# A change to a kernel

A Trainium2 kernel in raw Bass. Each change is traced through the code before it is run; then its result is given, and at the end why.

## The inputs

From the reference program:

~~~python
D_MODEL = 1024
BATCH = 1
SEQ = 256
DEPTH = 2
HEAD_DIM = 64
N_HEADS_TOTAL = D_MODEL // HEAD_DIM
N_HEADS_A = N_HEADS_TOTAL // 4
N_HEADS_B = N_HEADS_TOTAL // 4
N_HEADS_C = N_HEADS_TOTAL // 2
N_KV_C = N_HEADS_C // 4
N_IDX_HEADS = 4
IDX_DIM = HEAD_DIM
TOPK_MAX = 256
WINDOW = 128
BLOCK = 128
ROPE_THETA = 10000.0
NORM_EPS = 1e-6
MIX_WIDTH = N_HEADS_TOTAL * HEAD_DIM
D_FF = -(-8 * D_MODEL // (3 * 256)) * 256
_COLS = (N_HEADS_A * HEAD_DIM, HEAD_DIM, HEAD_DIM,
         N_IDX_HEADS * IDX_DIM, IDX_DIM, N_IDX_HEADS,
         N_HEADS_B * HEAD_DIM, N_HEADS_B * HEAD_DIM, N_HEADS_B * HEAD_DIM,
         N_HEADS_C * HEAD_DIM, N_KV_C * HEAD_DIM, N_KV_C * HEAD_DIM)
IN_COLS = sum(_COLS)
CTX_LEN = 256
GRID_W = 64
EPS = 1e-6
A_HEADS = 4
A_QK = 128
A_V = 256
A_WIDTH = A_HEADS * A_V
A_CHUNK = 64
F_BIAS_LO = 3.0
F_BIAS_HI = 6.0
B_HEADS = 8
B_QK = 64
B_V = 128
B_WIDTH = B_HEADS * B_V
B_QBLOCK = 128
ROPE_AXIS_DIM = B_QK // 2
C_GROUPS = 4
N_BRANCH = 3
def setup_inputs(seed=0):
    out = dict(first_inputs(seed))
    for name, value in second_inputs(seed + 1).items():
        if name != "x":
            out[name + "_2"] = value
    return out
def setup_inputs(seed=0):
    import zlib
    import numpy as np
    out = dict(_drawn_inputs(seed))
    spreads = {}
    factors = {'ln1': 3.11,
     'ln2': 6.24,
     'qn_a': 8.0,
     'kn_a': 8.0,
     'qn_c': 8.0,
     'kn_c': 8.0,
     'sinks': 8.0,
     'g_out': 5.735,
     'norm_w_2': 8.0,
     'b_ada_2': 3.649,
     'a_norm_w_2': 8.0,
     'q_norm_w_2': 8.0,
     'k_norm_w_2': 8.0,
     'lambda_q1_2': 8.0,
     'lambda_k1_2': 8.0,
     'lambda_q2_2': 6.339,
     'lambda_k2_2': 8.0,
     'subln_w_2': 8.0}
    for name, (base, spread) in spreads.items():
        noise = np.random.default_rng([zlib.crc32(name.encode()), seed]).standard_normal(out[name].shape)
        drawn = base * np.exp(spread * noise) if base else spread * noise
        out[name] = jnp.asarray(drawn.astype(out[name].dtype))
    for name, factor in factors.items():
        out[name] = (out[name] * factor).astype(out[name].dtype)
    return out
~~~

## The kernel

This version passes the check below. Parts that the changes do not touch are left out, as marked.

~~~python
import numpy as np
import concourse.bass as bass
from concourse import mybir
from contextlib import ExitStack
P = 128
T = 256
D = 1024
KC = D // P
DEPTH = 2
D_FF = 2816
FC = D_FF // P
BEGUN = 1
# ... lines 13 to 19 left out
FIRST_UNITS = V_UNITS + QK_UNITS + WO_UNITS + FF_UNITS + DOWN_UNITS
SECOND = [("ag", 2), ("aqk", 8), ("av", 8), ("az", 8), ("ao", 8), ("amerge", 16),
# ... lines 22 to 32 left out
BESIDE = LAYER_GROUPS
LAYER_STEPS = (2 + BESIDE) * KC, 3 * KC
BESIDE_HALVES = 2 * BESIDE * KC
BESIDE_FIRST = 2 * (LEAD + 2 * KC)
# ... lines 37 to 42 stand in the diff
HEADS = {"c0": (6, 3, 1, 4, 0), "c1": (8, 4, 2, 6, 64), "a": (10, 5, 0, 0, 128), "b": (12, 14, 3, 2, 256)}
SCORED = [(g, n) for g in ("b", "c0", "c1", "a") for n in range(2)]
SOFT = SCORED[2:]
TILES = [("c0", 0), ("b", 0), ("c0", 1), ("b", 1), ("c1", 0), ("c1", 1), ("a", 0), ("a", 1)]
# ... lines 47 to 62 left out
CONST, COMMON_W = _places([("ident", P), ("ones", P), ("heads", P)])
FIRST_CONST, FIRST_W = _places([("rot", P), ("cos", T), ("sin", T), ("causal", 2 * T), ("strict", 2 * T),
                                ("band", 2 * T)])
SECOND_CONST, SECOND_W = _places([("axrot", P), ("axcos", T), ("axsin", T), ("lower", P), ("upper", P),
# ... lines 67 to 73 left out
def constants():
    f = np.float32
    first, second = np.zeros((P, COMMON_W + FIRST_W), f), np.zeros((P, COMMON_W + SECOND_W), f)
# ... lines 77 to 112 left out
    rows, more = angle(even), angle(odd)
# ... lines 114 to 120 left out
def build(nc, stream, mods, consts, consts2, par1, par2, lam, ccols, xT, ctxT, outT):
    f32, f32r, bf16 = mybir.dt.float32, mybir.dt.float32r, mybir.dt.bfloat16
    ALU, ACT, AX = mybir.AluOpType, mybir.ActivationFunctionType, mybir.AxisListType
    PER = FIRST_UNITS
# ... lines 125 to 127 left out
    def sem(name):
        return ctx.enter_context(nc.semaphore(name))
    C = sb("C", [P, CONST_W])
    XX = sb("XX", [P, KC, 2 * T])
    with nc.sbuf_tensor("ARF", [P, 16416], f32) as ARF:
        pass
    AR = sb("AR", [P, 16416], f32r)
    WH = sb("WH", [P, 4, KC, P], f32r)
    WL = sb("WL", [P, 4, KC, P], f32r)
# ... lines 137 to 144 left out
    M2 = sb("M2", [P, DEPTH, MOD2, 2])
    A2 = sb("A2", [P, DEPTH, KC, 2])
    COL = sb("COL", [P, 64])
    EPSC = sb("EPSC", [P, 2])
    UC = sb("UC", [P, 8, 4])
    LM = sb("LM", [P, 2 * DEPTH + 2 * DEPTH])
    LR = sb("LR", [P, 2, DEPTH])
    BC = sb("BC", [P, 2, 8])
    QN = sb("QN", [P, 3, 64])
    QV2 = M1[:, :, :].rearrange("p a b -> p (a b)")[:, 0:64]
    OC = P1[:, :, :].rearrange("p a b -> p (a b)")[:, 0:16 * KC].rearrange("p (i a b) -> p i a b", i=4, a=KC)
# ... lines 156 to 160 left out
    ident, ones, heads = const("ident"), const("ones"), const("heads")
# ... lines 162 to 195 left out
    SQ = work(7168, KC, T)
# ... lines 197 to 201 left out
    QRS, QV = work(22336, 2, 3, 4), work(22360, 2, 3, 4)
    TOP = work(22384, 2, 8)
    H2 = AR[:, 0:8192].rearrange("p (s k t) -> p s k t", s=2, k=KC)
    Y2 = AR[:, 8192:16384].rearrange("p (s k t) -> p s k t", s=2, k=KC)
    YB = work(0, KC, 2 * T)
# ... lines 207 to 209 left out
    SQ2 = work(12288, KC, 2 * T)
# ... lines 211 to 216 left out
    EBF, EBL = (work(8192, 2, 10, P, of=x) for x in (WORK, WR))
# ... lines 218 to 221 left out
    EBH = work(19456, 2, 10, P, of=WR)
# ... lines 223 to 226 left out
    NX2, RS2 = work(16384, KC, 2 * T), work(20480, 2, 2 * T)
# ... lines 228 to 237 left out
    PS = ctx.enter_context(nc.psum_tensor("PS", [P, 8, 512], f32))
# ... lines 239 to 244 left out
    unit_done = sem("unit_done")
    bank_read = [sem(f"bank_read{i}") for i in range(4)]
# ... lines 247 to 249 left out
    mod_used, group_read, mods_ready = (sem(n) for n in ("mod_used", "group_read", "mods_ready"))
    dve_chain, act_chain = sem("dve_chain"), sem("act_chain")
    cexp, cact = sem("cexp"), sem("cact")
    sq_done, sum_done, rstd_done = sem("sq_done"), sem("sum_done"), sem("rstd_done")
    sq_added, ctx_sq, ctx_added = sem("sq_added"), sem("ctx_sq"), sem("ctx_added")
    nx_done, nhi_done, norm_done = sem("nx_done"), sem("nhi_done"), sem("norm_done")
    ms_done, mr_done, rx_done, k_normed = sem("ms_done"), sem("mr_done"), sem("rx_done"), sem("k_normed")
    stats_done, qs_read, qs_done, band_done, sel_done = (
        sem(n) for n in ("stats_done", "qs_read", "qs_done", "band_done", "sel_done"))
# ... lines 259 to 262 left out
    rope_done = sem("rope_done")
    scores, masked, exped = sem("scores"), sem("masked"), sem("exped")
    turned, pt_ready, pv_done, o_read = sem("turned"), sem("pt_ready"), sem("pv_done"), sem("o_read")
    o_summed = sem("o_summed")
    bl, bq = sem("bl"), sem("bq")
# ... lines 268 to 273 stand in the diff
    qk_hi, v_hi, cm_hi, cm_done = (sem(n) for n in ("qk_hi", "v_hi", "cm_hi", "cm_done"))
    ehi, elo, heads_sq, heads_rs, heads_normed, heads_turned = (
        sem(n) for n in ("ehi", "elo", "heads_sq", "heads_rs", "heads_normed", "heads_turned"))
    nmd, decayed, weighted, num_done, post_done = (sem(n) for n in ("nmd", "decayed", "weighted", "num_done", "post_done"))
    q2_read, q2_root, q2_done, prx = (sem(n) for n in ("q2_read", "q2_root", "q2_done", "prx"))
# ... lines 279 to 281 left out
    acc_done, ahi, a_done = (sem(n) for n in ("acc_done", "ahi", "a_done"))
    pms, prs, pscaled, prot, pcos, psin, p_done = (
        sem(n) for n in ("pms", "prs", "pscaled", "prot", "pcos", "psin", "p_done"))
# ... lines 285 to 294 left out
        def wait(self):
            self.eng.wait_ge(self.s, self.n)
    def earlier(u):
        layer = (FIRST_UNITS - DOWN_UNITS + KC) // 4
        done = min(u // FIRST_UNITS, DEPTH)
        return done * layer + (u - done * FIRST_UNITS) // 4
    def evicted(eng, u):
        eng.wait_ge(bank_read[u % 4], earlier(u) + 1)
# ... lines 303 to 322 left out
    def looped(eng, base, count, step, body):
        with eng.Fori(0, count // step) as i:
            for j in range(step):
                body(i, j)
# ... lines 327 to 332 left out
    def cover(d, c, l):
        low = 2 * l
# ... lines 335 to 363 left out
        parts, last = unit_cuts(l), 8 * per_head(l) - 1
# ... lines 365 to 385 left out
    def score_runs(d, l):
        runs = []
        for (c, a), n in cells(d, l).items():
            at = score_at(c, a, l)
            if runs and runs[-1][1] + runs[-1][2] * P == at:
                runs[-1][2] += 1
            else:
# ... lines 393 to 399 stand in the diff
            moving, all_moving, ymoving = H2[:, :, :, t0:], H2, Y2[:, :, :, t0:]
# ... lines 401 to 417 stand in the diff
                else:
                    feature_unit(b, i, j, moving, n)
            for j in range(2, 8):
                qk(0, j)
            token_pair(st["av"], 0, 0, H2, 0, 4)
            pe.wait_ge(gdve, l + 1)
            pe.wait_ge(gexp, l + 1)
            for at, rows in ((0, GI), (32, TG)):
                for d in range(2):
                    for c in range(4):
                        to = at + (4 * d + c) * 4
                        last = pe.transpose(PS[:, 7, to:to + 4], rows[0:4, d, c * P:(c + 1) * P], ident[0:4, 0:4])
            last.then_inc(gturn, 1)
            for j in (2, 4, 6):
                token_pair(st["av"], 0, j, H2, 0, 4)
# ... lines 433 to 441 left out
            def head_scores(h):
                if h:
                    pe.wait_ge(weighted, 8 * l + 2 * h)
                for c in range(4):
                    a = max(2 * l, 2 * (c // 2))
                    at = score_at(c, a, l)
                    out, keys = FLAT[:, at:at + (4 - a) * P], slice(c * P, (c + 1) * P)
# ... lines 449 to 452 left out
            def numerator(e, first):
# ... lines 454 to 460 left out
                for a in range(first, first + 2):
                    bank = pair_bank(e, first, l) + a - first
                    from_ = [c for c in range(4) if (c, a) in at]
                    for i, c in enumerate(from_):
                        begin, end = i == 0, i == len(from_) - 1
                        high, low = EBH[:, d, at[c, a], :], EBL[:, d, at[c, a], :]
# ... lines 467 to 567 left out
            def score(f):
# ... lines 569 to 572 left out
                for m in range(2):
                    rows = slice(64 * m, 64 * m + 64)
# ... lines 575 to 595 left out
            def piece(x, begin, end):
# ... lines 597 to 607 left out
                if end == KC:
                    last.then_inc(unit_done, 1)
# ... lines 610 to 635 left out
            for x in range(4):
                token_pair(st["cu"], 0, 2 * x, H2, 2 * l, 4)
# ... lines 638 to 654 left out
            for i, (p, y) in enumerate(items):
# ... lines 656 to 660 left out
                    x, bank = 2 * y + o, PS[:, 4 + i % 4, o * T:(o + 1) * T]
                    for e, (a, b) in enumerate(((0, P + 1), (P + 1, T))):
                        table = dft[:, (2 + 2 * o + e) * P:(3 + 2 * o + e) * P]
                        last = pe.matmul(bank[:, a:b], table, KB[:, x, p * T + a:p * T + b], start=True, stop=True)
# ... lines 665 to 671 stand in the diff
            if x < 8:
                evicted(pool, stages(l)["bq"] + x)
                src = YB[:, x, T:]
            else:
# ... lines 676 to 691 left out
            cosine(l, 15)
            first = st["bv"] + 4
        lows(first, total)
    def second_act(act, done, next_high, high_half, exponentials, sigmoids, gate_functions, inverse_root, chain, root, squared):
# ... lines 696 to 711 stand in the diff
                    bank = (b + j) % 4
                    act.activation(dst[:, bass.ds(4 * i + j, 1), lo:], PS[:, bank:bank + 1, 0:2 * T - lo],
                                   ACT.Copy).then_inc(bank_read[bank], 1)
                    next_high(b, i, j)
                return body
            def values(b):
                def body(j):
                    done(b, 0, j)
# ... lines 720 to 723 left out
                    next_high(b, 0, j)
                return body
            def halves(b):
                def body(j):
                    done(b, 0, j)
# ... lines 729 to 733 left out
                    next_high(b, 0, j)
                return body
            u = st["ag"]
            done(u, 0, 0)
            act.activation(GT, PS[:, u % 4, :], ACT.Identity,
                           bias=P2[:, l, PAR2["bif"]:PAR2["bif"] + 1]).then_inc(bank_read[u % 4], 1)
            next_high(u, 0, 0)
            next_high(u, 0, 1)
# ... lines 742 to 752 left out
            act.activation(CF[0:4, :, :], CF[0:4, :, :], ACT.Ln, bias=EPSC[0:4, 1:2]).then_inc(gprep, 1)
# ... lines 754 to 779 left out
            def decays(e):
# ... lines 781 to 786 left out
                for c in range(4):
                    bias = UC[:, 4 * d + c, h:h + 1]
# ... lines 789 to 903 left out
            def exps(f):
# ... lines 905 to 909 left out
                for m in range(2):
                    at = 16 * q + 2 * h + m
                    sums = BC[:, f % 2, 5:6] if m else OC[:, 0, h, q:q + 1]
                    last = act.activation(PB[:, f % 2, m, 0:keys], PS[:, 2 * (f % 2) + m, 0:keys], ACT.Exp,
                                          bias=BC[:, f % 2, 2 + m:3 + m], scale=QN[:, 1, at:at + 1], accum_out=sums)
# ... lines 915 to 978 left out
            def acc_high(k):
                act.wait_ge(acc_done, (2 * l + 1) * KC + k + 1 + BEGUN)
                act.activation(H2[:, 0, k, t0:], ACC[:, k, t0:], ACT.Copy).then_inc(ahi, 1)
            merge("cmerge", 2, acc_high)
            exponentials()
            if l == DEPTH - 1:
                for i in range(2):
# ... lines 986 to 1005 stand in the diff
                    cut = slice((1 - c) * T, (2 - c) * T)
# ... lines 1007 to 1020 stand in the diff
            chain(dve.tensor_scalar(CMX[0:64, :, :], NX2[0:64, 0:2, :], 0.0, None, ALU.mult))
            chain(dve.tensor_copy(VH[:, :, :, T:T + 2], ones[:, 0:32].rearrange("p (b h c) -> p b h c", b=4, h=4)))
            chain(dve.tensor_tensor(PICK, ident[:, 0:4], ident[:, 32:36], ALU.add))
            def scan_forward(dst, src, other, op):
                chain.wait()
                chain(dve.tensor_tensor_scan(dst[0:4, 0, :], src[0:4, 0, :], other(slice(0, 2 * T), 0), 0.0, op, op))
            def scan_back(dst, src, other, op):
                chain(dve.tensor_tensor_scan(dst[0:4, 1, 0:T][:, ::-1], src[0:4, 1, 0:T][:, ::-1],
                                             other(slice(0, T), 1)[:, ::-1], 0.0, op, op))
                chain.wait()
                chain(dve.tensor_tensor_scan(dst[0:4, 1, T:][:, ::-1], src[0:4, 1, T:][:, ::-1],
                                             other(slice(T, 2 * T), 1)[:, ::-1], dst[0:4, 1, 0:1], op, op))
            none, same = (lambda cut, d: TG[0:4, d, cut]), (lambda cut, d: GI[0:4, d, cut])
            def gates(x):
                if x == 1:
                    dve.wait_ge(gprep, l + 1)
                    chain.wait()
                    chain(dve.scalar_tensor_tensor(GF[0:4, :, :], GF[0:4, :, :], 0.0, CF[0:4, :, :], ALU.min,
                                                   ALU.subtract))
# ... lines 1040 to 1042 left out
                if x == 3:
                    chain.wait()
                    chain(dve.tensor_tensor(GI[0:4, :, :], GI[0:4, :, :], CF[0:4, :, :], ALU.subtract))
# ... lines 1046 to 1054 left out
            for x in range(8):
                lo, scale = (0, float(P) ** -0.5) if x % 2 else (t0, 1.0)
                dve.wait_ge(qk_hi, 8 * l + x + 1)
                dve.scalar_tensor_tensor(QKL[:, x, lo:], PS[:, (b + x) % 4, 0:2 * T - lo], scale,
                                         QKH[:, x, lo:].bitcast(f32), ALU.mult,
                                         ALU.subtract).then_inc(bank_read[(b + x) % 4], 1)
# ... lines 1061 to 1063 left out
            for x in range(8):
                row = x % 2 * 2
                dve.wait_ge(v_hi, 8 * l + x + 1)
                dve.tensor_tensor(VL[:, row:row + 2, x // 2, :], PS[:, (b + x) % 4, :].rearrange("p (b c) -> p b c", b=2),
                                  VH[:, row:row + 2, x // 2, 0:T].bitcast(f32),
                                  ALU.subtract).then_inc(bank_read[(b + x) % 4], 1)
                next_low(b, 0, x)
                if x == 1:
                    dve.wait_ge(cm_hi, l + 1)
                    dve.tensor_tensor(CMX[32:36, :, :], CM[0:4, :, :], CMX[0:4, :, :].bitcast(f32),
                                      ALU.subtract).then_inc(cm_done, 1)
# ... lines 1075 to 1094 left out
            def low_part(e):
                d, cut = e % 2, slice(0, len(cells(e % 2, l)))
                dve.wait_ge(ehi, 8 * l + e + 1)
                dve.tensor_tensor(EBL[:, d, cut, :], EBF[:, d, cut, :], EBH[:, d, cut, :].bitcast(f32),
                                  ALU.subtract).then_inc(elo, 1)
            def post(e, first):
                d, h, past = e % 2, e // 2, pairs_past(e, first, l)
                sums = PS[:, pair_bank(e, first, l):pair_bank(e, first, l) + 2, :]
# ... lines 1103 to 1155 left out
            def y_low(k):
                dve.wait_ge(yhi, 24 * l + k + 1)
                dve.tensor_tensor(Y2[:, 1, k, t0:], G[:, k, t0:], Y2[:, 0, k, t0:].bitcast(f32),
                                  ALU.subtract).then_inc(y_done, 1)
# ... lines 1160 to 1173 left out
            def z_gate(name, branch):
                b = st[name]
                def body(i, j):
# ... lines 1177 to 1186 left out
                    dve.tensor_tensor(Y2[:, 1, bass.ds(4 * i + j, 1), t0:], yb,
                                      Y2[:, 0, bass.ds(4 * i + j, 1), t0:].bitcast(f32), ALU.subtract).then_inc(y_done, 1)
# ... lines 1189 to 1318 left out
            sums, total_of, spread, var = (OC[:, i, :, 2 * l:] for i in (1, 0, 2, 3))
            chain(dve.scalar_tensor_tensor(spread, total_of, EPS, total_of, ALU.mult, ALU.mult))
            chain.wait()
            dve.scalar_tensor_tensor(var, sums, 1.0 / P, spread, ALU.mult, ALU.add).then_inc(var2, 1)
# ... lines 1323 to 1329 left out
            def b_low(k):
                dve.wait_ge(yhi, 24 * l + 8 + k + 1)
                dve.tensor_tensor(Y2[:, 1, k, t0:], YB[:, k, t0:], Y2[:, 0, k, t0:].bitcast(f32),
                                  ALU.subtract).then_inc(y_done, 1)
# ... lines 1334 to 1347 left out
            for i, (p, y) in enumerate(items):
                dve.wait_ge(f_copied, copied + i + 1)
                first, second = (x.rearrange("p (e c b) -> p c e b", e=2, c=2)
# ... lines 1351 to 1357 left out
            for i, (p, y) in enumerate(items):
                dve.wait_ge(f_copied, copied + len(items) + i + 1)
                bank = PS[:, 4 + i % 4, :].rearrange("p (o t) -> p o t", o=2)
                rows = YB[:, 2 * y:2 * y + 2, p * T:(p + 1) * T]
                cosines, sines = (x.rearrange("p o (a b) -> p o a b", a=2)
                                  for x in (bank[:, :, 0:P], SINES[:, i % 4, :, :]))
                after = rows[:, :, P:T].rearrange("p o (b a) -> p o a b", a=2)
                until = rows[:, :, 1:P + 1][:, :, ::-1].rearrange("p o (b a) -> p o a b", a=2)
                chain(dve.tensor_tensor(after, cosines, sines, ALU.add))
                dve.tensor_copy(rows[:, :, 0:1], bank[:, :, P:P + 1])
                chain.wait()
                dve.tensor_tensor(until, cosines, sines, ALU.subtract).then_inc(f2_read, 1)
            dve.wait_ge(f2_read, past + len(items))
            z_gate("cz", 2)
            def acc_low(k):
                dve.wait_ge(ahi, l * KC + k + 1)
                dve.tensor_tensor(H2[:, 1, k, t0:], ACC[:, k, t0:], H2[:, 0, k, t0:].bitcast(f32),
                                  ALU.subtract).then_inc(a_done, 1)
            merge("cmerge", 2, acc_low)
            b = st["out"]
            def residual(i, j, squares=False):
                bank, k = (b + j) % 4, 4 * i + j
                if squares and k >= 2:
                    squares_added(idx + 1, k - 1, SQ2[:, 0, :], SQ2[:, k - 1, :])
                done(b, i, j)
                for p in parts(l):
                    x = XX[:, bass.ds(4 * i + j, 1), p * T:(p + 1) * T]
                    ins = dve.scalar_tensor_tensor(x, PS[:, bank:bank + 1, p * T - t0:(p + 1) * T - t0],
                                                   M2[:, l, bass.ds(4 * i + (16 + j), 1), 1 - p], x, ALU.mult, ALU.add)
                ins.then_inc(bank_read[bank], 1)
                next_low(b, i, j)
            if l == DEPTH - 1:
                for i in range(2):
# ... lines 1391 to 1399 stand in the diff
    def finish(sp):
        for k in range(KC):
            u = stages(DEPTH - 1)["out"] + k
            sp.wait_ge(bank_read[u % 4], earlier(u) + 1)
# ... lines 1404 to 1406 left out
    def _(sp):
# ... lines 1408 to 1423 left out
        def unit(v, i=0):
            for half in range(2):
# ... lines 1426 to 1429 left out
                cut = slice(half * KC // 2, (half + 1) * KC // 2)
                sp.dma_start(raw(v, half), stream[4 * i + v, :, cut, :]).then_inc(raw_signal(v, half), 16)
        def units(first, end):
# ... lines 1433 to 1461 left out
        for l in range(DEPTH):
            for v in range(PER):
# ... lines 1464 to 1473 left out
                if l == DEPTH - 1 and v == IN_UNITS + WO_UNITS + 24:
                    sp.wait_ge(turned, 8 * DEPTH)
                    sp.dma_start(XX[:, :, 0:T], ctxT).then_inc(later_in, 16)
# ... lines 1477 to 1482 left out
    def _(pool):
        def cosine(l, r):
            at, chunks = ROPES[r]
# ... lines 1486 to 1495 left out
            pool.tensor_tensor(RO[:, r % 2, 0:chunks, :], F[:, at:at + chunks, :], cos, ALU.mult).then_inc(cosd, 1)
        cut = slice(KC // 2, KC)
        def low(u, i=0):
            pool.wait_ge(hi_done, 8 * i + (2 * u + 2))
            pool.tensor_tensor(WL[:, u % 4, cut, :], raw(u, 1),
                               WH[:, u % 4, cut, :].bitcast(f32), ALU.subtract).then_inc(lo_done[1], 1)
# ... lines 1502 to 1509 left out
        def hidden(l, first):
            with pool.Fori(0, FF_UNITS // 4) as i:
                for j in range(4):
                    low(first + j, i)
                    if j % 2:
                        pool.wait_ge(ffhi, 2 * i + (l * FC + j // 2 + 1))
                        chunk = bass.ds(2 * i + j // 2, 1)
                        pool.tensor_tensor(HID[:, 1, chunk, :], GATE[:, 2:3, :], HID[:, 0, chunk, :].bitcast(f32),
                                           ALU.subtract).then_inc(ff_done, 1)
        first = 0
        for l in range(DEPTH):
            base, end = l * PER, l * PER + IN_UNITS + 4
# ... lines 1522 to 1535 left out
    def _(pe):
# ... lines 1537 to 1558 left out
        def unit_wait(base, i, j):
            u = base + j
            for half in range(2):
                pe.wait_ge(lo_done[half], 4 * i + (u + 1))
            if u >= 4:
                pe.wait_ge(bank_read[u % 4], i + earlier(u))
            return u
        def feature_unit(base, i, j, moving, n, ready=None, bank=None):
            u = unit_wait(base, i, j)
            for k in range(KC):
                if ready is not None:
                    pe.wait_ge(ready[0], ready[1] + k + 1)
                out = PS[:, u % 4 if bank is None else bank, 0:n]
                pe.matmul(out, WH[:, u % 4, k, :], moving[:, 0, k, :], start=(k == 0), stop=False)
                pe.matmul(out, WH[:, u % 4, k, :], moving[:, 1, k, :], start=False, stop=False)
                last = pe.matmul(out, WL[:, u % 4, k, :], moving[:, 0, k, :], start=False, stop=(k == KC - 1))
            last.then_inc(unit_done, 1)
        def units_begun(group, index, between=None):
            for u, moving, n in group:
                unit_wait(u, 0, 0)
            for k in range(KC):
                pe.wait_ge(nhi_done, index * KC + k + 1)
                for u, moving, n in group:
                    out = PS[:, u % 4, 0:n]
                    pe.matmul(out, WH[:, u % 4, k, :], moving[:, 0, k, :], start=(k == 0), stop=False)
                    pe.matmul(out, WL[:, u % 4, k, :], moving[:, 0, k, :], start=False, stop=False)
            for x, (u, moving, n) in enumerate(group):
                for k in range(KC):
                    if x == 0:
                        pe.wait_ge(norm_done, index * KC + k + 1)
                    last = pe.matmul(PS[:, u % 4, 0:n], WH[:, u % 4, k, :], moving[:, 1, k, :], start=False,
                                     stop=(k == KC - 1))
                last.then_inc(unit_done, 1)
                if x == 0 and between is not None:
                    between()
        def token_pair(base, i, j, still, first, end, ready=None, only=None):
            u, half = base + j, (end - first) // 2
            blocks = range(end - first) if only is None else [only]
# ... lines 1597 to 1601 left out
            for b in blocks:
                at = (b % half) * 2 * P
                out = PS[:, (u + b // half) % 4, at:at + 2 * P].rearrange("p (a c) -> p a c", a=2)
                cut = slice((first + b) * P, (first + b + 1) * P)
                both = slice(u % 4, u % 4 + 2)
                for k in range(KC):
                    if ready is not None:
                        pe.wait_ge(ready[0], ready[1] + k + 1)
                    pe.matmul(out, still[:, 0, k, cut], WH[:, both, k, :], start=(k == 0), stop=False)
                    pe.matmul(out, still[:, 0, k, cut], WL[:, both, k, :], start=False, stop=False)
                    last = pe.matmul(out, still[:, 1, k, cut], WH[:, both, k, :], start=False,
                                     stop=(k == KC - 1))
            if end - first - 1 in blocks:
                last.then_inc(unit_done, 2)
        def down_unit(l, base, i, j):
# ... lines 1617 to 1621 left out
            for k in range(KC if j % 3 < 2 else FC - 2 * KC):
                kk = (j % 3) * KC + k
                pe.wait_ge(ff_done, l * FC + kk + 1 + BEGUN)
                pe.matmul(PS[:, b, 0:T], WH[:, u % 4, k, :], HID[:, 0, kk, :], start=(kk == 0), stop=False)
                pe.matmul(PS[:, b, 0:T], WH[:, u % 4, k, :], HID[:, 1, kk, :], start=False, stop=False)
# ... lines 1627 to 1633 stand in the diff
            def norm_sums(half):
                index = 2 * l + half
                pe.wait_ge(common_in, 32)
                if index:
                    pe.wait_ge(sq_added, index)
                    pe.matmul(PS[:, 6, 0:T], ones, SQ[:, 0, :], start=True, stop=False)
                for k in range(KC - 1 if index else 0, KC):
                    pe.wait_ge(sq_done, index * KC + k + 1)
                    last = pe.matmul(PS[:, 6, 0:T], ones, SQ[:, k, :], start=(k == 0), stop=(k == KC - 1))
                last.then_inc(sum_done, 1)
# ... lines 1644 to 1653 left out
            def unit(x):
                feature_unit(base, 0, x, H1, T)
            def key_sums(c):
                for x in KEYS[2:] if c else KEYS[:2]:
                    evicted(pe, base + x)
# ... lines 1659 to 1662 left out
                cut = slice(2, 3) if c else slice(0, 2)
                pe.matmul(PS[:, 4, 0:(2 - c) * T], heads, SQK[:, cut, :], start=True, stop=True).then_inc(ms_done, 1)
            def query_sums(chunks):
# ... lines 1666 to 1675 left out
            def rotate(r):
                first, chunks = ROPES[r]
# ... lines 1678 to 1839 left out
    def _(act):
        chain = Chain(act, act_chain)
        def split_high(u, i, rounds):
            for half in range(2):
                cut = slice(half * KC // 2, (half + 1) * KC // 2)
                raw_wait(act, u, half, 4 * rounds * i)
                act.activation(WH[:, u % 4, cut, :], raw(u, half), ACT.Copy).then_inc(hi_done, 1)
        def high_half(u, half):
            cut = slice(half * KC // 2, (half + 1) * KC // 2)
            raw_wait(act, u, half)
            act.activation(WH[:, u % 4, cut, :], raw(u, half), ACT.Copy).then_inc(hi_done, 1)
        def next_high(base, i, j, rounds=1):
            act.wait_ge(unit_done, 4 * rounds * i + (base + j + 1))
            if isinstance(i, int) and 4 * rounds * i + base + j + 4 >= total:
                return
            split_high(base + j + 4, i, rounds)
        def done(base, i, j, rounds=1):
            act.wait_ge(unit_done, 4 * rounds * i + (base + j + 1))
# ... lines 1858 to 1863 left out
        def inverse_root(y, v, sums, scale, read, done, square=None):
# ... lines 1865 to 1873 left out
            if square is None:
                act.activation(y, y, ACT.Exp, scale=-0.5).then_inc(done, 1)
            else:
                chain(act.activation(y, y, ACT.Exp, scale=-0.5))
                chain.wait()
                act.activation(square, y, ACT.Square).then_inc(done, 1)
        def root(y, sums, scale, done):
            chain(act.activation(y, sums, ACT.Ln, bias=EPSC[:, 0:1], scale=scale))
            chain.wait()
            act.activation(y, y, ACT.Exp, scale=-0.5).then_inc(done, 1)
        def squared(x, dst):
            act.activation(dst, x, ACT.Square).then_inc(sq_done, 1)
        def norm(l, half):
# ... lines 1887 to 1889 left out
            act.wait_ge(sum_done, 2 * l + half + 1)
# ... lines 1891 to 1894 left out
            for k in range(KC):
                act.wait_ge(nx_done, (2 * l + half) * KC + k + 1)
                at = 24 * half + k
                act.activation(H1[:, 0, k, :], NX[:, k, :], ACT.Identity,
                               bias=M1[:, l, at:at + 1]).then_inc(nhi_done, 1)
# ... lines 1900 to 1902 left out
        def first_layer(l):
# ... lines 1904 to 1935 left out
            def exps(name, n):
# ... lines 1937 to 1943 left out
                for p in range(4):
                    last = act.activation(PR[:, n, p, 0:w], banks(n)[:, p, 0:w], ACT.Exp,
                                          bias=COL[:, c + 4 + p:c + 5 + p], scale=QRS[:, n, g, p:p + 1],
                                          accum_out=COL[:, c + 8 + p:c + 9 + p])
                last.then_inc(exped, 1)
            def stick_logs(n):
# ... lines 1950 to 1955 left out
                act.activation(dst, dst, ACT.Ln, bias=EPSC[:, 1:2]).then_inc(bl, 1)
# ... lines 1957 to 2040 left out
            for j in range(DOWN_UNITS):
# ... lines 2042 to 2044 left out
                if j % 3 == 0 and l == DEPTH - 1:
                    act.activation(SQ2[:, k, 0:T], XX[:, k, 0:T], ACT.Square).then_inc(ctx_sq, 1)
# ... lines 2047 to 2059 left out
    def _(dve):
        chain = Chain(dve, dve_chain)
        def split_low(u, i, rounds):
            dve.wait_ge(hi_done, 8 * rounds * i + (2 * u + 1))
            cut = slice(0, KC // 2)
            dve.tensor_tensor(WL[:, u % 4, cut, :], raw(u, 0), WH[:, u % 4, cut, :].bitcast(f32),
                              ALU.subtract).then_inc(lo_done[0], 1)
        def next_low(base, i, j, rounds=1):
            if isinstance(i, int) and 4 * rounds * i + base + j + 4 >= total:
                return
            split_low(base + j + 4, i, rounds)
        def done(base, i, j, rounds=1):
            dve.wait_ge(unit_done, 4 * rounds * i + (base + j + 1))
# ... lines 2073 to 2082 left out
        def refined(y, t, sums, scale):
            chain(dve.scalar_tensor_tensor(t, sums, EPS / scale, y, ALU.add, ALU.mult))
            chain.wait()
            chain(dve.scalar_tensor_tensor(t, t, -0.5 * scale, y, ALU.mult, ALU.mult))
            chain.wait()
            chain(dve.scalar_tensor_tensor(y, t, 1.5, y, ALU.add, ALU.mult))
            chain.wait()
        def squares_added(index, k, first, other):
            dve.wait_ge(sq_done, index * KC + k + 1)
            if k > 1:
                chain.wait()
            ins = dve.tensor_tensor(first, first, other, ALU.add)
            if k == KC - 2:
                ins.then_inc(sq_added, 1)
            else:
                chain(ins)
        def norm(l, half):
            dve.wait_ge(rstd_done, 2 * l + half + 1)
# ... lines 2101 to 2106 left out
            def low(k):
                dve.wait_ge(nhi_done, (2 * l + half) * KC + k + 1)
                at = 24 * half + k
                dve.scalar_tensor_tensor(H1[:, 1, k, :], NX[:, k, :], M1[:, l, at:at + 1],
                                         H1[:, 0, k, :].bitcast(f32), ALU.add, ALU.subtract).then_inc(norm_done, 1)
            for k in range(KC):
                dve.scalar_tensor_tensor(NX[:, k, :], X[:, k, :], A1[:, l, half, k:k + 1], RS[:, 1, :],
                                         ALU.mult, ALU.mult).then_inc(nx_done, 1)
# ... lines 2115 to 2118 left out
        def extract(g):
# ... lines 2120 to 2128 left out
            bias = PAR1["bmod"] + at
# ... lines 2130 to 2149 left out
        def modulated():
            dve.wait_ge(mod_read, BESIDE_HALVES)
            bias = PAR1["bmod"]
# ... lines 2153 to 2155 left out
        def columns2():
# ... lines 2157 to 2160 left out
            ins.then_inc(mods_ready, 1)
            dve.wait_ge(mods_ready, 1)
# ... lines 2163 to 2180 left out
        def first_layer(l):
# ... lines 2182 to 2187 left out
            def rope(r):
                first, chunks = ROPES[r]
# ... lines 2190 to 2192 left out
                dve.tensor_tensor(SN[:, r % 2, 0:chunks, :], rotated, turned_by, ALU.mult).then_inc(rot_read, 1)
# ... lines 2194 to 2238 left out
            if l == 0:
                dve.wait_ge(consts_in, 16)
                dve.tensor_copy(BAND, const("band", 2 * T).rearrange("p (n t) -> p n t", n=2))
                dve.tensor_copy(IDB, ident).then_inc(band_done, 1)
# ... lines 2243 to 2271 left out
            def stick_sums(n):
# ... lines 2273 to 2282 left out
                dve.tensor_tensor(SM[:, n, :, 0:w], SM[:, n, :, 0:w], STK[:, :, 0:w], ALU.subtract).then_inc(bq, 1)
# ... lines 2284 to 2301 left out
            def end(name, n):
# ... lines 2303 to 2370 left out
            for k in range(KC):
                g = PAR1["gout"] + k
                dve.wait_ge(ohi, l * KC + k + 1)
                dve.scalar_tensor_tensor(OS[:, 1, k, :], PS[:, 1 + k % 6, 0:T], P1[:, l, g:g + 1],
                                         OS[:, 0, k, :].bitcast(f32), ALU.mult, ALU.subtract).then_inc(olo, 1)
# ... lines 2376 to 2418 left out
            sums = SQ2[:, :, T:2 * T] if last else SQ
# ... lines 2420 to 2466 left out
def _weights(a):
# ... lines 2468 to 2475 left out
    for l in range(DEPTH):
# ... lines 2477 to 2483 left out
        both = np.stack([a["w_gate"][l].reshape(D, FC, P), a["w_up"][l].reshape(D, FC, P)], 2)
# ... lines 2485 to 2491 left out
    for l in range(DEPTH):
        w = a["w_in_2"][l]
        cuts = np.cumsum([512, 512, 1024, 16, 1024, 1024, 1024, 1024, 1024, 1024, 1024, 1024])
        aq, ak, av, ag, ao, az, bq, bk, bv, bz, cu, cz, mg = np.split(w, cuts, axis=1)
# ... lines 2496 to 2519 left out
def _modulations(a):
# ... lines 2521 to 2523 left out
    rows = np.ascontiguousarray(a["w_mod"][1].T).reshape(BESIDE * KC, 2, P, D).transpose(0, 2, 1, 3)
    first = BESIDE_FIRST // 2
# ... lines 2526 to 2555 left out
def _laid_out(a):
    p1, p2, lam = _parameters(a)
    first, second = constants()
# ... lines 2559 to 2574 left out
~~~

## The check

Each version is built for the chip and then run in the instruction-level simulator with its race detector on. The run must end, and the outputs must be finite and agree with the reference within bounds. A version can fail by a data race, a semaphore race, a deadlock, NaN or inf, wrong values, a read of memory that it has not written, or a refusal by the build. The simulator fills memory that was never written with NaN and refuses most reads of bytes that still belong to an earlier tile.

## Change 1, to the kernel above

~~~diff
--- before.py
+++ after.py
@@ -37,6 +37,7 @@
 IN_UNITS = V_UNITS + QK_UNITS
 KEY_I, VALUES, QUERY_C, QUERY_A = 2, 4, 10, 14
 KEYS = (3, 8, 9)
+WHOLE_OUT = 5
 GAIN_OF = {3: 7, 8: 7, 9: 2, **{QUERY_C + i: 3 for i in range(4)}, QUERY_A: 0, QUERY_A + 1: 0}
 ROPES = ((0, 2), (2, 1), (3, 2), (6, 2), (8, 2), (5, 1), (10, 2))
 KEY_ROPES = {2: 1, 5: 2}
@@ -268,6 +269,7 @@
     osum, ors, o_scaled, o_turned, ohi, olo = (sem(n) for n in ("osum", "ors", "o_scaled", "o_turned", "ohi", "olo"))
     ffsig, ffhi, ff_done = sem("ffsig"), sem("ffhi"), sem("ff_done")
     out_done = sem("out_done")
+    x_projected, x_added = sem("x_projected"), sem("x_added")
     lam_r, lam_e, lam_done = sem("lam_r"), sem("lam_e"), sem("lam_done")
     gprep, gdve, gexp, gturn, uc_done = (sem(n) for n in ("gprep", "gdve", "gexp", "gturn", "uc_done"))
     st_done, nm_full, nms = (sem(n) for n in ("st_done", "nm_full", "nms"))
@@ -393,7 +395,7 @@
                 runs.append([n, at, 1])
         return runs
     FLAT = PS[:, :, :].rearrange("p b n -> p (b n)")
-    def second_pe(pe, feature_unit, token_pair, units_begun):
+    def second_pe(pe, feature_unit, token_pair, units_begun, unit_wait):
         def layer(l):
             st, t0 = stages(l), l * T
             idx = 4 + l
@@ -401,17 +403,62 @@
             n = 2 * T - t0
             if l == 0:
                 pe.wait_ge(ctx_added, 1)
-            pe.wait_ge(sq_added, idx)
-            pe.matmul(PS[:, 6, :], ones, SQ2[:, 0, :], start=True, stop=False)
-            pe.wait_ge(sq_done, idx * KC + KC)
-            pe.matmul(PS[:, 6, :] if l else PS[:, 6, T:2 * T], ones, SQ2[:, KC - 1, :] if l else SQ2[:, KC - 1, T:2 * T],
-                      start=False, stop=True).then_inc(sum_done, 1)
+                pe.wait_ge(sq_added, idx)
+                pe.matmul(PS[:, 6, :], ones, SQ2[:, 0, :], start=True, stop=False)
+                pe.wait_ge(sq_done, idx * KC + KC)
+                pe.matmul(PS[:, 6, T:2 * T], ones, SQ2[:, KC - 1, T:2 * T],
+                          start=False, stop=True).then_inc(sum_done, 1)
+            def half_sums(c):
+                cut = slice((1 - c) * T, (2 - c) * T)
+                pe.wait_ge(sq_added, idx + c)
+                pe.matmul(PS[:, 6, cut], ones, SQ2[:, 0, cut], start=True, stop=False)
+                pe.wait_ge(sq_done, idx * KC + KC + c * (KC - WHOLE_OUT))
+                pe.matmul(PS[:, 6, cut], ones, SQ2[:, KC - 1, cut], start=False, stop=True).then_inc(sum_done, 1)
+            def begun_by_halves():
+                ag, first, both = st["ag"], st["aqk"], st["aqk"] + 1
+                rows, context = slice(T, 2 * T), slice(0, T)
+                def high_part(u, k, out, cut):
+                    pe.matmul(PS[:, u % 4, out], WH[:, u % 4, k, :], H2[:, 0, k, cut], start=(k == 0), stop=False)
+                    pe.matmul(PS[:, u % 4, out], WL[:, u % 4, k, :], H2[:, 0, k, cut], start=False, stop=False)
+                def low_part(u, k, out, cut):
+                    return pe.matmul(PS[:, u % 4, out], WH[:, u % 4, k, :], H2[:, 1, k, cut], start=False,
+                                     stop=(k == KC - 1))
+                def context_half(u):
+                    for k in range(KC):
+                        pe.wait_ge(nhi_done, (idx + 1) * KC + k + 1)
+                        high_part(u, k, context, context)
+                    for k in range(KC):
+                        pe.wait_ge(norm_done, (idx + 1) * KC + k + 1)
+                        last = low_part(u, k, context, context)
+                    last.then_inc(unit_done, 1)
+                for u in (ag, ag + 1, first):
+                    unit_wait(u, 0, 0)
+                for k in range(KC):
+                    pe.wait_ge(nhi_done, idx * KC + k + 1)
+                    high_part(ag, k, rows, rows)
+                    high_part(first, k, context, rows)
+                    if k == 3:
+                        half_sums(1)
+                unit_wait(both, 0, 0)
+                for k in range(KC):
+                    high_part(both, k, rows, rows)
+                for u, out, end in ((ag, rows, KC), (both, rows, KC), (first, context, KC - 1)):
+                    for k in range(end):
+                        pe.wait_ge(norm_done, idx * KC + k + 1)
+                        low_part(u, k, out, rows)
+                context_half(ag)
+                pe.matmul(PS[:, (ag + 1) % 4, 0:P], ident, ident, start=True, stop=True).then_inc(unit_done, 1)
+                low_part(first, KC - 1, context, rows).then_inc(unit_done, 1)
+                context_half(both)
             def filler():
                 for half in range(2):
                     pe.wait_ge(lo_done[half], st["ag"] + 2)
                 pe.matmul(PS[:, (st["ag"] + 1) % 4, 0:P], ident, ident, start=True, stop=True).then_inc(unit_done, 1)
             b = st["aqk"]
-            units_begun([(st["ag"], all_moving, 2 * T), (b, moving, n), (b + 1, all_moving, 2 * T)], idx, filler)
+            if l:
+                begun_by_halves()
+            else:
+                units_begun([(st["ag"], all_moving, 2 * T), (b, moving, n), (b + 1, all_moving, 2 * T)], idx, filler)
             def qk(i, j):
                 if j % 2:
                     feature_unit(b, i, j, all_moving, 2 * T)
@@ -665,7 +712,32 @@
                 last.then_inc(f2, 1)
             looped(pe, st["cz"], 8, 4, lambda i, j: feature_unit(st["cz"], i, j, moving, n))
             merge(st["cmerge"], 2)
-            looped(pe, st["out"], 8, 4, lambda i, j: feature_unit(st["out"], i, j, moving, n, (a_done, l * KC)))
+            if l == DEPTH - 1:
+                looped(pe, st["out"], 8, 4, lambda i, j: feature_unit(st["out"], i, j, moving, n, (a_done, l * KC)))
+                return
+            for k in range(WHOLE_OUT):
+                feature_unit(st["out"], 0, k, moving, n, (a_done, l * KC))
+            def out_half(c, o, between=None):
+                u, cut = st["out"] + o, slice((1 - c) * T, (2 - c) * T)
+                for k in range(KC):
+                    out = PS[:, u % 4, cut]
+                    pe.matmul(out, WH[:, u % 4, k, :], H2[:, 0, k, cut], start=(k == 0), stop=False)
+                    pe.matmul(out, WH[:, u % 4, k, :], H2[:, 1, k, cut], start=False, stop=False)
+                    last = pe.matmul(out, WL[:, u % 4, k, :], H2[:, 0, k, cut], start=False, stop=(k == KC - 1))
+                    if k == 3 and between is not None:
+                        between()
+                last.then_inc(unit_done if c else x_projected, 1)
+            def row_sums():
+                cut = slice(T, 2 * T)
+                pe.wait_ge(sq_added, idx + 1)
+                pe.matmul(PS[:, 6, cut], ones, SQ2[:, 0, cut], start=True, stop=False)
+                pe.wait_ge(sq_done, (idx + 1) * KC + KC)
+                pe.matmul(PS[:, 6, cut], ones, SQ2[:, KC - 1, cut], start=False, stop=True).then_inc(sum_done, 1)
+            for o in range(WHOLE_OUT, KC):
+                unit_wait(st["out"] + o, 0, 0)
+                out_half(0, o)
+            for o in range(WHOLE_OUT, KC):
+                out_half(1, o, row_sums if o == WHOLE_OUT else None)
         return layer
     def second_pool(pool, lows, first):
         def cosine(l, x):
@@ -696,16 +768,27 @@
         def layer(l):
             st, t0 = stages(l), l * T
             idx, n = 4 + l, 2 * T - l * T
-            act.wait_ge(sum_done, idx + 1)
-            root(RS2[:, 1, :], PS[:, 6, :], 1.0 / D, rstd_done)
-            act.wait_ge(mods_ready, 1)
-            for k in range(KC):
-                act.wait_ge(nx_done, idx * KC + k + 1)
-                for c in range(2):
-                    cut = slice((1 - c) * T, (2 - c) * T)
-                    last = act.activation(H2[:, 0, k, cut], NX2[:, k, cut], ACT.Identity,
-                                          bias=M2[:, l, k, c:c + 1])
-                last.then_inc(nhi_done, 1)
+            if l == 0:
+                act.wait_ge(sum_done, idx + 1)
+                root(RS2[:, 1, :], PS[:, 6, :], 1.0 / D, rstd_done)
+                act.wait_ge(mods_ready, 1)
+                for k in range(KC):
+                    act.wait_ge(nx_done, idx * KC + k + 1)
+                    for c in range(2):
+                        cut = slice((1 - c) * T, (2 - c) * T)
+                        last = act.activation(H2[:, 0, k, cut], NX2[:, k, cut], ACT.Identity,
+                                              bias=M2[:, l, k, c:c + 1])
+                    last.then_inc(nhi_done, 1)
+            def half_root(c):
+                cut = slice((1 - c) * T, (2 - c) * T)
+                act.wait_ge(sum_done, idx + 2 + c)
+                root(RS2[:, 1, cut], PS[:, 6, cut], 1.0 / D, rstd_done)
+            def half_high(c, chunks):
+                cut = slice((1 - c) * T, (2 - c) * T)
+                for k in chunks:
+                    act.wait_ge(nx_done, (idx + 1 + c) * KC + k + 1)
+                    act.activation(H2[:, 0, k, cut], NX2[:, k, cut], ACT.Identity,
+                                   bias=M2[:, l + 1, k, c:c + 1]).then_inc(nhi_done, 1)
             def copied(b, dst, lo, scale=1.0):
                 def body(i, j):
                     done(b, i, j)
@@ -986,20 +1069,61 @@
                     for j in range(4):
                         next_high(st["out"], i, j)
             else:
-                for k in range(KC):
-                    if k < KC - 1:
-                        next_high(st["out"], 0, k)
+                for k in range(WHOLE_OUT):
+                    next_high(st["out"], 0, k)
                     evicted(act, st["out"] + k)
                     squared(XX[:, k, :], SQ2[:, k, :])
-                next_high(st["out"], 0, KC - 1)
+                for k in range(WHOLE_OUT, KC):
+                    act.wait_ge(x_added, k - WHOLE_OUT + 1)
+                    squared(XX[:, k, T:2 * T], SQ2[:, k, T:2 * T])
+                half_root(0)
+                next_high(st["out"], 0, 5)
+                evicted(act, st["out"] + 5)
+                squared(XX[:, 5, 0:T], SQ2[:, 5, 0:T])
+                half_high(0, range(4))
+                next_high(st["out"], 0, 6)
+                evicted(act, st["out"] + 6)
+                squared(XX[:, 6, 0:T], SQ2[:, 6, 0:T])
+                half_high(0, range(4, KC))
+                next_high(st["out"], 0, 7)
+                evicted(act, st["out"] + 7)
+                squared(XX[:, 7, 0:T], SQ2[:, 7, 0:T])
+                half_root(1)
+                half_high(1, range(KC))
         for l in range(DEPTH):
             layer(l)
     def second_dve(dve, done, next_low, refine, chain, refined, squares_added):
         def layer(l):
             st, t0 = stages(l), l * T
             idx, n = 4 + l, 2 * T - l * T
-            dve.wait_ge(rstd_done, idx + 1)
-            refined(RS2[:, 1, :], RS2[:, 0, :], PS[:, 6, :], 1.0 / D)
+            if l == 0:
+                dve.wait_ge(rstd_done, idx + 1)
+                refined(RS2[:, 1, :], RS2[:, 0, :], PS[:, 6, :], 1.0 / D)
+            def half_refined(c):
+                cut = slice((1 - c) * T, (2 - c) * T)
+                dve.wait_ge(rstd_done, idx + 2 + c)
+                refined(RS2[:, 1, cut], RS2[:, 0, cut], PS[:, 6, cut], 1.0 / D)
+            def half_scaled(c, chunks):
+                cut = slice((1 - c) * T, (2 - c) * T)
+                for k in chunks:
+                    dve.scalar_tensor_tensor(NX2[:, k, cut], XX[:, k, cut], A2[:, l + 1, k, c:c + 1],
+                                             RS2[:, 1, cut], ALU.mult, ALU.mult).then_inc(nx_done, 1)
+            def half_low(c, chunks):
+                cut = slice((1 - c) * T, (2 - c) * T)
+                for k in chunks:
+                    dve.wait_ge(nhi_done, (idx + 1 + c) * KC + k + 1)
+                    dve.scalar_tensor_tensor(H2[:, 1, k, cut], NX2[:, k, cut], M2[:, l + 1, k, c:c + 1],
+                                             H2[:, 0, k, cut].bitcast(f32), ALU.add,
+                                             ALU.subtract).then_inc(norm_done, 1)
+            def half_squares(c, k):
+                cut = slice((1 - c) * T, (2 - c) * T)
+                dve.wait_ge(sq_done, (idx + 1) * KC + k + 1 + c * (KC - WHOLE_OUT))
+                chain.wait()
+                ins = dve.tensor_tensor(SQ2[:, 0, cut], SQ2[:, 0, cut], SQ2[:, k, cut], ALU.add)
+                if k == KC - 2:
+                    ins.then_inc(sq_added, 1)
+                else:
+                    chain(ins)
             def low(k):
                 dve.wait_ge(nhi_done, idx * KC + k + 1)
                 for c in range(2):
@@ -1007,14 +1131,15 @@
                     ins = dve.scalar_tensor_tensor(H2[:, 1, k, cut], NX2[:, k, cut], M2[:, l, k, c:c + 1],
                                                    H2[:, 0, k, cut].bitcast(f32), ALU.add, ALU.subtract)
                 ins.then_inc(norm_done, 1)
-            for k in range(KC):
-                for c in range(2):
-                    cut = slice((1 - c) * T, (2 - c) * T)
-                    ins = dve.scalar_tensor_tensor(NX2[:, k, cut], XX[:, k, cut], A2[:, l, k, c:c + 1],
-                                                   RS2[:, 1, cut], ALU.mult, ALU.mult)
-                ins.then_inc(nx_done, 1)
-            for k in range(KC):
-                low(k)
+            if l == 0:
+                for k in range(KC):
+                    for c in range(2):
+                        cut = slice((1 - c) * T, (2 - c) * T)
+                        ins = dve.scalar_tensor_tensor(NX2[:, k, cut], XX[:, k, cut], A2[:, l, k, c:c + 1],
+                                                       RS2[:, 1, cut], ALU.mult, ALU.mult)
+                    ins.then_inc(nx_done, 1)
+                for k in range(KC):
+                    low(k)
             next_low(st["ag"], 0, 0)
             next_low(st["ag"], 0, 1)
             chain(dve.memset(TG[0:4, :, :], 0.0))
@@ -1391,9 +1516,39 @@
                     for j in range(4):
                         residual(i, j)
             else:
-                for i in range(2):
-                    for j in range(4):
-                        residual(i, j, True)
+                for k in range(WHOLE_OUT):
+                    residual(k // 4, k % 4, True)
+                squares_added(idx + 1, 4, SQ2[:, 0, :], SQ2[:, 4, :])
+                def half_residual(c, k):
+                    cut, bank = slice((1 - c) * T, (2 - c) * T), (b + k) % 4
+                    if c:
+                        done(b, 0, k)
+                    else:
+                        dve.wait_ge(x_projected, k - WHOLE_OUT + 1)
+                    dve.scalar_tensor_tensor(XX[:, k, cut], PS[:, bank, cut], M2[:, l, 16 + k, c:c + 1],
+                                             XX[:, k, cut], ALU.mult,
+                                             ALU.add).then_inc(bank_read[bank] if c else x_added, 1)
+                half_residual(0, 5)
+                half_residual(0, 6)
+                half_squares(0, 5)
+                half_squares(0, 6)
+                half_residual(0, 7)
+                half_refined(0)
+                half_residual(1, 5)
+                half_scaled(0, range(4))
+                next_low(b, 0, 5)
+                half_scaled(0, range(4, KC))
+                half_residual(1, 6)
+                next_low(b, 0, 6)
+                half_squares(1, 5)
+                half_residual(1, 7)
+                half_squares(1, 6)
+                half_low(0, range(4))
+                next_low(b, 0, 7)
+                half_refined(1)
+                half_low(0, range(4, KC))
+                half_scaled(1, range(KC))
+                half_low(1, range(KC))
         dve.wait_ge(consts2_in, 16)
         for l in range(DEPTH):
             layer(l)
@@ -1627,7 +1782,7 @@
                 last = pe.matmul(PS[:, b, 0:T], WL[:, u % 4, k, :], HID[:, 0, kk, :], start=False,
                                  stop=(kk == FC - 1))
             last.then_inc(unit_done, 1)
-        second = second_pe(pe, feature_unit, token_pair, units_begun)
+        second = second_pe(pe, feature_unit, token_pair, units_begun, unit_wait)
         def first_layer(l):
             base = l * PER
             at = LEAD + l * LAYER_STEPS[0]
~~~

### Trace

1. Hunks in order.
 - `WHOLE_OUT = 5`, and semaphores `x_projected`, `x_added`.
 - PE, second part: the sum matmuls run only for l = 0. New `half_sums` (bank 6) and `begun_by_halves` (banks of ag..ag+3) serve l = 1. The l = 0 `out` loop becomes five whole units, then `out_half` for 5..7, with `row_sums` inside.
 - ACT: the norm head runs only for l = 0. `half_root` and `half_high` move to the tail of layer 0, with split squares.
 - DVE: the same split, with `half_refined`, `half_scaled`, `half_low`, `half_squares`, `half_residual`.
 - `unit_wait` is passed to `second_pe`.

2. Do the sum counts agree? For l = 0, idx = 4, and `sum_done` reaches 5 at the layer's head. `row_sums` makes 6 and `half_sums(1)` makes 7. `half_root(c)` waits idx+2+c, which is 6 and 7. `rstd_done` runs 5, 6, 7 against the same waits in `half_refined`. These match.

3. Squares: `sq_done` is 40 before index 5. Five whole squares give 45, rows 5..7 give 48, context 5..7 give 51. `half_squares` waits for 46 and 47 (c = 0), then 49 and 50 (c = 1). `row_sums` waits 48. `half_sums(1)` has idx = 5 and waits 40+8+3 = 51. `sq_added` is 4, then 5 from `half_squares(0, 6)` and 6 from `half_squares(1, 6)`; the waits are 5 and 6. Chunk 4 is added by the explicit `squares_added(idx + 1, 4, ...)`, chunks 1..3 by `residual` at k = 2..4, and chunk 7 enters by its own matmul. No chunk is missed.

4. `nx_done`, `nhi_done` and `norm_done` stand at 40 after idx 4. Rows take 41..48 and context 49..56. `half_high` waits (5+c)*8+k+1 and `half_low` the same. PE waits 5*8+k+1 for rows and 6*8+k+1 for context. They match.

5. Can the crossed queues lock?
 - PE runs `out_half(0, 5..7)`, then four chunks of `out_half(1, 5)`, then waits for `sq_added` 5 and `sq_done` 48. DVE reaches these through `half_residual(0, 5..7)`, whose waits are x_projected 1..3, already issued by PE. ACT needs x_added 1..3, given by the same lines.
 - ACT's `next_high(5)` needs out+5 finished, which follows `row_sums`. ACT's `half_root(0)` stands before it and needs only `sum_done` 6.
 - DVE's `next_low(b, 0, 6)` needs the high part that ACT makes after `half_high(0, range(4))`. Those four, and all eight, scaled chunks precede it on DVE.
 - `half_squares(1, 6)` needs 50, which ACT gives before `half_high(0, range(4, KC))`; its operand comes from `half_residual(1, 6)`, earlier on DVE.
 - `next_low(b, 0, 7)` needs ACT to pass `half_high(0, 4..7)`, whose inputs are already made.
 - `half_root(1)` needs PE at k = 3 of `begun_by_halves`. PE by then needs lows of ag, ag+1 and aqk, made by `next_low` 4, 5, 6, and rows 41..44 of `nhi_done`. The low of aqk+1 is asked for only after `half_sums`.
 No cycle appears in the printed waits.

6. Weight slots: `next_high(out, 0, 5)` refills slot (out+5)%4 after `unit_done` for out+5, which is raised only by the context half. The rows half raises `x_projected` instead. The slot is therefore not overwritten between halves.

7. Is `unit_done` still in order in layer 1? The increments come from `context_half(ag)`, the ident matmul for ag+1, the withheld `low_part(first, KC - 1, ...)`, then `context_half(both)`. This is the unit order. `first` writes columns 0:T from `rows`, which is what `moving` with n = T gave.

8. Accumulation bits: the Trainium skill's PSUM page says a starting matmul clears written-bits over the whole bank in the quadrants written. Are two open groups in one bank? Rows of `ag` run high then low through k = 7 before `context_half(ag)` starts; `both` likewise. `out_half(0, o)` ends before `out_half(1, o)` starts. On bank 6, `row_sums` stops before `half_sums(1)`. Only bits are cleared, so finished row data survives.

9. Bank 6: does `half_sums(1)` write while DVE or ACT still reads the rows? Its wait on `sq_added` 6 follows `half_refined(0)` on DVE, whose final `chain.wait()` completes the reads. ACT's reading `Ln` precedes `rstd_done` 6. Ordered, even at bank grain.

10. H2: rows are overwritten by `half_high(0)` after `sum_done` 6, issued behind `out_half(0, 7)`. That page says matmuls complete in program order, so reads of the rows are over. `out_half(1, ...)` reads only columns 0:T. Context is overwritten after `sum_done` 7, behind `out_half(1, 7)`. Disjoint or ordered.

11. XX on DVE: `half_scaled(0)` reads rows written by `half_residual(0, k)`. `rstd_done` 6 follows `sum_done` 6, `sq_done` 48 and `x_added` 3, so the writes have landed. Context goes through `bank_read`, `evicted`, `sq_done` 51 and `rstd_done` 7. `SQ2[:, 0, cut]` has `chain.wait()` before each addition.

12. `out_half(1, 5)` writes columns 0:T of bank (out+5)%4. `half_residual(0, 5)` reads columns T:2T of it. What orders them? PE's first four chunks wait on nothing from DVE; the first such wait is inside `row_sums`, after k = 3. So same-bank accesses by two engines are unordered, though the bytes are disjoint. The skill's PSUM page says a same-time access to a bank and quadrant is a collision even at disjoint columns. For overlap, DVE must lag behind `out_half(0, 6)` and `out_half(0, 7)`, 48 matmuls of 256 columns, at least about 5 µs at the warm rate. Its preceding work is one residual and `squares_added` 4, behind ACT's `next_high(4)` and one square: about five short operations. Overlap in time looks unlikely. Units 6 and 7 are closed by `sq_done` 48 in `row_sums`.

13. Operands: `half_residual` takes one PSUM input and a [P, 1] scalar `M2[:, l, 16 + k, c:c + 1]`; c = 1 is columns 0:T, agreeing with the old `1 - p`. `A2` and `M2` of layer 1 are read after the `mods_ready` wait of layer 0. NX2 and RS2 are written after the sums, as the old head of layer 1 did. Some WORK neighbours are unseen.

14. Weighing: counts, order and addresses close. The riskiest access is step 12's: its bytes are disjoint, but no line closes it at bank grain; only timing keeps it apart. A detector ordering whole banks would report a data race. The forecast is a pass, with that reservation.

Verdict before the run: it passes the check (chance of passing: 71 in 100).

### Result

The version failed with a data race.

~~~text
PsumBankConflict: PSUM bank conflict (core 0): PE WRITE(PS) and the earlier DVE READ(PS) both use PSUM bank 3, partitions 0-31, and nothing orders them: the earlier instruction is DVE instruction #1576 and engine PE is only synchronized with DVE instructions through #1570.
Prior Instruction I-22117 : DVE TensorScalarPtr wait:S[x_projected]>=1 out=[dt.float32@XX_set+2816:[[4096, 128], [1, 256]]] in=[dt.float32@PS_set+1792:[[4096, 128], [1, 256]], dt.float32@M2_set+42:[[96, 128], [1, 1]], dt.float32@XX_set+2816:[[4096, 128], [1, 256]]] op0=AluOpType.mult reverse0=False op1=AluOpType.add reverse1=False apply_transpose=False is_tensor_scalar_addr=False is_scalar_tensor_tensor=True is_tensor_tensor_scan=False negate_second_output=False  update:S[x_added]++1
Current Instruction I-10664 :  PE Matmult out=[dt.float32@PS_set+1536:[[4096, 128], [1, 256]]] in=[dt.float32r@AR_set:[[16416, 128], [1, 256]], dt.float32r@WH_set+3072:[[4096, 128], [1, 128]]] start_tensor_calc=True stop_tensor_calc=False tile_size=(128, 128) tile_position=(0, 0) 
~~~

## Trying a fix

Step 12 found this: PE's write is the first matmul of `out_half(1, 5)` in bank 3, columns from 1536; DVE #1576 is `half_residual(0, 5)`, reading from 1792. PE's knowledge stops at #1570. It must wait for that residual's `x_added` before starting the context half.

~~~diff
--- before.py
+++ after.py
@@ -738,4 +738,5 @@
                 out_half(0, o)
             for o in range(WHOLE_OUT, KC):
+                pe.wait_ge(x_added, o - WHOLE_OUT + 1)
                 out_half(1, o, row_sums if o == WHOLE_OUT else None)
         return layer
~~~

`x_added` is raised by the very read that conflicts, so waits for 1, 2 and 3 put each context half behind the row residual of its bank. No cycle arises: those residuals need only `x_projected` 1 to 3, which PE raises before this loop, and squares already due. All increments come from DVE in order. What remains is a second fault behind the first, perhaps in left-out aliases of `NX2`; that seems the smaller chance. Chance of passing: 82 in 100.

The patched version passed the check.

The pass confirms that waiting for `x_added` closes the reported pair, and the check met no second fault behind it; the patched version was not run on a chip. It cures the fault and gives up the overlap of the first four chunks of `out_half(1, 5)` with DVE's work up to `half_residual(0, 5)`. The waits for 2 and 3 repeat an order that `sq_done` 48 already gave. "columns from 1536" is an offset in `PS`: column 0 of bank 3.

## Why change 1 failed

The deciding rule, in the message and on the Trainium skill's PSUM page, is that two engines are kept apart by bank and quadrant, whatever the columns. Before the change DVE read a whole unit after `unit_done`, and the bank's next writer waited behind that read; the second half has no such wait.

On a chip the page makes overlap a `PSUM_COLLISION` with mostly wrong read data, so harm is possible.

The trace in hindsight. Step 12 found the exact pair, then set it aside with "Overlap in time looks unlikely", and step 14 forecast a pass with that reservation. Step 14 even named the report that a detector ordering whole banks would give, yet let an estimated distance of 48 matmuls stand in for an order. The check runs a race detector, and the result counts an unordered PSUM bank conflict as a failure, so the missing wait was already the finding.

The estimate was weak as well. `residual(k // 4, k % 4, True)` at k = 4 ends in `next_low`, whose `hi_done` comes from ACT behind `raw_wait`, likely a wait on streamed weights. A late transfer could then hold DVE for a time that five short operations do not bound.

The clearing of units 6 and 7 by `sq_done` 48 holds. The counts in steps 2 to 4 recount correctly, and the patched version passed with them unchanged.

To carry over. When two engines use different columns of one PSUM bank in the same quadrant, as when a unit's output is split into column halves, look for a wait that orders one access behind the other; disjoint columns and an estimated time gap do not order them.
